# A change to a kernel

A Trainium2 kernel in raw Bass. Each change is traced through the code before it is run; then its result is given, and at the end why.

## The inputs

From the reference program:

~~~python
D_MODEL = 2048
BATCH = 1
SEQ = 256
DEPTH = 1
POOL_WINDOWS = (2, 4, 8, 16)
POOL_GROUPS = 4
POOL_GROUP_DIM = D_MODEL // 16
POOL_WIDTH = POOL_GROUPS * POOL_GROUP_DIM
GDN_HEAD_DIM = 128
GDN_HEADS = (3 * D_MODEL // 8) // GDN_HEAD_DIM
GDN_WIDTH = GDN_HEADS * GDN_HEAD_DIM
GDN_CONV = 4
GDN_CHUNK = 64
LRU_BLOCK_DIM = 128
LRU_WIDTH = D_MODEL - POOL_WIDTH - GDN_WIDTH
LRU_BLOCKS = LRU_WIDTH // LRU_BLOCK_DIM
LRU_CONV = 4
LRU_C = 8.0
IN_SIZES = (POOL_WIDTH, GDN_WIDTH, GDN_WIDTH, GDN_WIDTH, GDN_WIDTH, GDN_HEADS, GDN_HEADS, LRU_WIDTH, LRU_WIDTH)
IN_COLS = POOL_WIDTH + 4 * GDN_WIDTH + 2 * GDN_HEADS + 2 * LRU_WIDTH
D_FF = 3 * D_MODEL
FFN_CONV = 3
EPS = 1e-6
DEPTH_2 = 2
CHUNK = 64
Q_BLOCK = 128
N_BRANCH = 3
BRANCH_WIDTH = D_MODEL // 2
A_NOPE = 128
A_ROPE = 64
A_V = 128
A_HEADS = BRANCH_WIDTH // A_V
A_Q_RANK = D_MODEL // 4
A_KV_RANK = D_MODEL // 8
A_ROPE_THETA = 10000.0
B_DK = 64
B_DV = 128
B_HEADS = BRANCH_WIDTH // B_DV
B_ROT = B_DK // 4
def setup_inputs(seed=0):
    out = dict(first_inputs(seed))
    for name, value in second_inputs(seed + 1).items():
        if name != "x":
            out[name + "_2"] = value
    return out
def setup_inputs(seed=0):
    import zlib
    import numpy as np
    out = dict(_drawn_inputs(seed))
    spreads = {}
    factors = {'norm1_w': 3.225,
     'pool_b': 8.0,
     'gdn_norm_w': 5.776,
     'lru_conv_b': 2.809,
     'lru_ba': 8.0,
     'lru_bx': 8.0,
     'norm2_w': 3.378,
     'g_pre_2': 4.1,
     'a_g_cq_2': 8.0,
     'a_g_ckv_2': 8.0,
     'a_g_q_2': 8.0,
     'a_g_k_2': 8.0,
     'b_g_q_2': 8.0,
     'b_g_k_2': 8.0,
     'b_g_sub_2': 8.0,
     'c_g_q_2': 8.0,
     'c_g_k_2': 8.0,
     'c_rel_bias_2': 4.687}
    for name, (base, spread) in spreads.items():
        noise = np.random.default_rng([zlib.crc32(name.encode()), seed]).standard_normal(out[name].shape)
        drawn = base * np.exp(spread * noise) if base else spread * noise
        out[name] = jnp.asarray(drawn.astype(out[name].dtype))
    for name, factor in factors.items():
        out[name] = (out[name] * factor).astype(out[name].dtype)
    return out
~~~

## The kernel

This version passes the check below. Parts that the changes do not touch are left out, as marked.

~~~python
from contextlib import ExitStack
import concourse.bass as bass
import numpy as np
from concourse import mybir
F32 = mybir.dt.float32
F32R = mybir.dt.float32r
ALU = mybir.AluOpType
ACT = mybir.ActivationFunctionType
LN_EXP = "natural_log_exp_and_others"
GELU_TANH = "gelu_apprx_tanh_and_others"
SIGMOID = "sigmoid_and_others"
P = 128
# ... lines 13 to 80 left out
def build_program(nc, t, out):
    with ExitStack() as ctx:
# ... lines 83 to 105 left out
        bank = [ctx.enter_context(nc.psum_tensor(f"bank{i}", [P, 512], F32)) for i in range(2)]
# ... lines 107 to 282 left out
        pd, py = sig, pre
# ... lines 284 to 1303 left out
def hybrid_layers(nc, t, out, ctx, S, g):
# ... lines 1305 to 1308 left out
    bank, m, sqx, tn, rn, mid = (g[k] for k in ("bank", "m", "sqx", "tn", "rn", "mixed"))
# ... lines 1310 to 1313 left out
    with ExitStack() as scope:
# ... lines 1315 to 1375 left out
        def walk(eng, l, pair_body, head_body, comb_body, latents, pair_hooks, pair_tail, head_hooks, head_tail, table):
# ... lines 1377 to 1379 left out
            def later_pair(i):
                def hooks(k):
                    pair_tail(l, i - 2, k)
                    pair_hooks(l, i - 1, k)
                return hooks
# ... lines 1385 to 1391 left out
            def later_head(br, two, e):
                def hooks(k):
                    head_hooks(l, br, two - 1 + e, 1 - e, k)
                    head_tail(l, br, two - 1, e, k)
                return hooks
            def last_head(br, i):
                def hooks(k):
                    if k % 2 == 0:
                        step = 2 * (i % 2) + k // 2
                        if i < 2:
                            later_head(br, pairs, 0)(step)
                        else:
                            head_tail(l, br, pairs - 1, 1, step)
                return hooks
# ... lines 1406 to 1543 left out
        def _(act):
# ... lines 1545 to 1593 left out
            def out_hi(T, slot):
                act.wait_ge(S["o_gated"], T + 1)
                act.activation(mid[:, slot, 0:SEQ], oy[:, :].unsqueeze(1), ACT.Copy).then_inc(S["hi_out"], 1)
            def pair_hooks(l, j, k):
                T, pair = head_no(l, BR_A, 2 * j), l * (NH // 2) + j
                if k == ("mid", 0):
# ... lines 1600 to 1643 left out
            def pair_body(l, i, hooks):
                n, pair = base(l) + L_A + i, l * (NH // 2) + i
                T = head_no(l, BR_A, 2 * i)
                for b in range(4):
                    cols = {1: UQ, 2: HALF}.get(b, UNIT)
                    hooks(("front", b))
# ... lines 1650 to 1652 left out
                    hooks(("mid", b))
                    split_hi_part(act, n + (b + 1) // 4, (b + 1) % 4, 1, cols)
                    hooks(b)
# ... lines 1656 to 1681 left out
            def head_body(l, br, two, e, hooks):
                i = 2 * two + e
                n, T = base(l) + (L_B, L_C)[br - 1] + i, head_no(l, br, i)
                for b in range(4):
                    hooks(("front", b))
                    split_hi_part(act, n + (b + 1) // 4, (b + 1) % 4, 0)
                    hooks(("mid", b))
                    split_hi_part(act, n + (b + 1) // 4, (b + 1) % 4, 1)
                    hooks(b)
# ... lines 1691 to 1707 left out
            def comb_body(l, br, i, hooks, split_y=False):
                n = base(l) + L_COMB[br] + i
                for b in range(4):
                    split_hi(act, n + (b + 1) // 4, (b + 1) % 4, (HALF, UNIT)[b % 2])
                    hooks(b)
# ... lines 1713 to 1720 left out
                if split_y:
                    act.wait_ge(S["y_done"], l * 2 * KT + KT + 2 * i + 2)
                    act.activation(mid[:, bass.ds(2 * i + 8, 2), 0:SEQ], y[:, bass.ds(2 * i, 2), :], ACT.Copy).then_inc(S["y_hi"], 1)
            for l in range(NL):
# ... lines 1725 to 1739 left out
                def latent_hi(part):
                    at, n = LATENT[part]
                    act.wait_ge(S["lat_n"], 7 * l + at + n)
                    act.activation(mid[:, LAT + at:LAT + at + n, 0:SEQ], y[:, 8 + at:8 + at + n, :], ACT.Copy).then_inc(S["lat_hi"], 1)
# ... lines 1744 to 1772 left out
                for c in range(2):
                    act.activation(mid[:, 4 * c:4 * c + 4, 0:SEQ], y[:, 8 + 4 * c:12 + 4 * c, :], ACT.Copy).then_inc(S["y_hi"], 1)
# ... lines 1775 to 1788 left out
        def _(dve):
# ... lines 1790 to 1807 left out
            def rotate(T, B):
                dve.wait_ge(S["score1"], B)
                dve.wait_ge(S["qk_n"], 2 * T + 2)
                dve.memset(stat[:, 3, 2:3], 0.0)
                dve.stream_shuffle(rs, rope, B_PARTNERS).then_inc(S["b_rot"], 1)
                dve.wait_ge(S["b_rot"], B + 1)
                dve.tensor_tensor(rs, rs, sin_b.unsqueeze(1).broadcast_to([P, 2, SEQ]), ALU.mult).then_inc(S["b_sin"], 1)
                dve.tensor_tensor(rope, rope, cos_b.unsqueeze(1).broadcast_to([P, 2, SEQ]), ALU.mult).then_inc(S["b_cos"], 1)
                dve.wait_ge(S["b_sin"], B + 1)
                dve.wait_ge(S["b_cos"], B + 1)
                for k, r in enumerate((slice(0, 64), slice(64, P))):
                    dve.tensor_tensor(qk[r, k, :], rope[r, 0, :], rs[r, 0, :], ALU.add).then_inc(S["b_rope"], 1)
                dve.tensor_tensor(qk[:, 2, :], rope[:, 1, :], rs[:, 1, :], ALU.add).then_inc(S["b_rope"], 1)
            def maxima(br, T, B):
                dve.wait_ge(S["p_tr"], T)
                for c in range(2 if br == BR_B else 1):
                    cnt = B if c else T
                    dve.wait_ge(S[f"score{c}"], cnt + 1)
                    if br == BR_C:
                        dve.wait_ge(S["bias_ok"], B + 1)
                    msk = bias_t if br == BR_C else mask
                    dve.memset(stat[:, 3, c:c + 1], 0.0)
                    for k, (a, b) in enumerate(((0, P), (P, 3 * P))):
                        ins = dve.tensor_tensor_reduce(sc[:, c, a:b], m[3 + c][:, a:b], msk[:, a:b], 1.0, -3.0e38, ALU.add,
                                                       ALU.max, stat[:, 2, 2 * c + k:2 * c + k + 1])
                        ins.then_inc(S[f"max{c}"], 1)
                    dve.wait_ge(S[f"max{c}"], 2 * cnt + 2)
                    dve.tensor_scalar(stat[:, 0, 2 * c:2 * c + 2], stat[:, 2, 2 * c:2 * c + 2], -1.0, None, ALU.mult).then_inc(S[f"neg_max{c}"], 1)
            def divide(br, T, B):
                dve.wait_ge(S["prob0"], 2 * T + 2)
                if br == BR_B:
                    dve.wait_ge(S["prob1"], 2 * B + 2)
                nstat = 4 if br == BR_B else 2
                dve.reciprocal(stat[:, 2, 0:nstat], stat[:, 1, 0:nstat]).then_inc(S["recip"], 1)
                dve.wait_ge(S["recip"], T + 1)
                if br == BR_B:
                    dve.tensor_scalar(stat[:, 2, 2:4], stat[:, 2, 2:4], lam[:, 4:5], None, ALU.mult).then_inc(S["b_lam"], 1)
                    dve.wait_ge(S["b_lam"], B + 1)
                for k, (a, b) in enumerate(((0, P), (P, 3 * P))):
                    dve.tensor_scalar(sc[:, 0, a:b], sc[:, 0, a:b], stat[:, 2, k:k + 1], None, ALU.mult).then_inc(S["p_norm"], 1)
                if br == BR_B:
                    dve.wait_ge(S["p_norm"], 2 * T + 2)
                    for k, (a, b) in enumerate(((0, P), (P, 3 * P))):
                        dve.scalar_tensor_tensor(sc[:, 0, a:b], sc[:, 1, a:b], stat[:, 2, 2 + k:3 + k], sc[:, 0, a:b],
                                                 ALU.mult, ALU.add).then_inc(S["b_diff"], 1)
            def out_low(B):
                dve.wait_ge(S["b_hi"], B + 1)
                dve.tensor_tensor(osq_r[:, SEQ:2 * SEQ], osq, osq_r[:, 0:SEQ].bitcast(F32), ALU.subtract).then_inc(S["b_low"], 1)
            def gate_out(br, T, B, e):
                o = m[2] if br == BR_A and e == 0 else m[5]
                dve.wait_ge(S["o_mm"], T + 1)
                dve.wait_ge(S["lo_out"], T)
                dve.wait_ge(S["hi_out"], T)
                if br == BR_B:
                    dve.wait_ge(S["b_rs"], B + 1)
                    dve.scalar_tensor_tensor(oy[:, :], o[:, 0:SEQ], gq[:, 4:5], ors, ALU.mult, ALU.mult).then_inc(S["b_on"], 1)
                    dve.wait_ge(S["b_on"], B + 1)
                dve.wait_ge(S["z_silu"], T + 1)
                dve.tensor_tensor(oy[:, :], oy[:, :] if br == BR_B else o[:, 0:SEQ], zs[:, e, :], ALU.mult).then_inc(S["o_gated"], 1)
            def out_lo(T, slot):
                dve.wait_ge(S["hi_out"], T + 1)
                dve.wait_ge(S["o_gated"], T + 1)
                dve.tensor_tensor(mid[:, slot, SEQ:2 * SEQ], oy[:, :].unsqueeze(1), mid[:, slot, 0:SEQ].bitcast(F32),
                                  ALU.subtract).then_inc(S["lo_out"], 1)
            def pair_turn(pair):
                dve.wait_ge(S["qr_n"], pair + 1)
                dve.memset(stat[:, 3, 2:3], 0.0)
                dve.stream_shuffle(rope[:, 1, :], rope[:, 0, :], A_PARTNERS).then_inc(S["qr_rot"], 1)
                dve.wait_ge(S["qr_rot"], pair + 1)
                dve.tensor_tensor(rope[:, 1, :], rope[:, 1, :], sin_a, ALU.mult).then_inc(S["qr_s"], 1)
                dve.tensor_tensor(rope[:, 0, :], rope[:, 0, :], cos_a, ALU.mult).then_inc(S["qr_s"], 1)
            def pair_rope(pair):
                dve.wait_ge(S["qk_zero"], 1)
                dve.wait_ge(S["qr_s"], 2 * pair + 2)
                for k, r in enumerate((slice(0, 64), slice(64, P))):
                    dve.tensor_tensor(qk[r, k, :], rope[r, 0, :], rope[r, 1, :], ALU.add).then_inc(S["qr_rope"], 1)
            def pair_hooks(l, j, k):
                T, pair = head_no(l, BR_A, 2 * j), l * (NH // 2) + j
                if k == ("mid", 0):
                    norm(l, BR_A, T, None, 0)
# ... lines 1888 to 1899 stand in the diff
            def pair_tail(l, j, k):
                T = head_no(l, BR_A, 2 * j)
                if k == 0:
                    out_lo(T, place(BR_A, 2 * j))
                    gate_out(BR_A, T + 1, None, 1)
                elif k == 1:
                    out_lo(T + 1, place(BR_A, 2 * j + 1))
            def head_hooks(l, br, two, e, k):
                j = 2 * two + e
                T, B = head_no(l, br, j), b_no(l, j)
                if k == 0:
                    norm(l, br, T, B, 0)
                    if e == 1:
                        z_one(T - 1, 0)
                        z_one(T, 1)
                    if br == BR_B:
                        rotate(T, B)
                elif k == 2:
                    maxima(br, T, B)
                    if br == BR_B:
                        divide(br, T, B)
                elif k == 3 and br == BR_C:
                    divide(br, T, B)
            def head_tail(l, br, two, e, k):
                j = 2 * two + e
                T, B = head_no(l, br, j), b_no(l, j)
                if k == 1 and br == BR_B:
                    out_low(B)
                elif k == 2:
                    gate_out(br, T, B, e)
                elif k == 3:
                    out_lo(T, place(br, j))
            def pair_body(l, i, hooks):
                n, pair = base(l) + L_A + i, l * (NH // 2) + i
                for b in range(4):
                    hooks(("front", b))
                    if b in (1, 2):
                        at_least(dve, "z_silu", head_no(l, BR_A, 2 * i))
# ... lines 1938 to 1950 stand in the diff
                    elif b == 3:
                        dve.wait_ge(S["qr_rs"], pair + 1)
                        dve.wait_ge(S["qr_pre"], pair + 1)
                        dve.scalar_tensor_tensor(rope[:, 0, :], pre[:, 2, :], gq[:, 1:2], ors, ALU.mult, ALU.mult).then_inc(S["qr_n"], 1)
                        pair_turn(pair)
            def head_body(l, br, two, e, hooks):
                i = 2 * two + e
                n, T = base(l) + (L_B, L_C)[br - 1] + i, head_no(l, br, i)
                for b in range(4):
                    hooks(("front", b))
                    split_lo_part(dve, n + (b + 1) // 4, (b + 1) % 4, 0)
                    hooks(("mid", b))
                    split_lo_part(dve, n + (b + 1) // 4, (b + 1) % 4, 1)
                    hooks(b)
                    if b < 2:
                        first_b = br == BR_B and isinstance(i, int) and i == 0 and b == 0
                        dve.wait_ge(S["qk_n"], 2 * T - 2 if first_b else 2 * T)
                    elif e == 0:
                        continue
                    else:
                        dve.wait_ge(S["z_silu"], T - 1)
                    dve.wait_ge(S["unit_done"], 4 * n + b + 1)
                    scaled(dve, pre[:, (0, 3, 7, 8)[b], :], bank[b % 2]).then_inc(S[f"bank{b % 2}"], 2 - e)
            def comb_body(l, br, i, hooks, split_y=False):
                n = base(l) + L_COMB[br] + i
                for b in range(4):
                    split_lo(dve, n + (b + 1) // 4, (b + 1) % 4, (HALF, UNIT)[b % 2])
                    hooks(b)
                    s = b // 2
                    if b % 2 == 0:
                        dve.wait_ge(S["bank1"], 2 * (n - N_FIRST) + s - 1)
                        evict(dve, n, b, sg[:, s, :])
                        continue
                    if shares_unit(br, i):
                        dve.wait_ge(S["gate_e"], shared_gate_no(l, br, i, s) + 1)
                        dve.tensor_scalar(sg[:, s, :], sg[:, s, :], 1e18, 1.0, ALU.min, ALU.add).then_inc(S["gate_1p"], 1)
                    dve.wait_ge(S["gate_sig"], gate_no(l, br, i, s) + 1)
                    dve.wait_ge(S["unit_done"], 4 * n + b + 1)
                    j = bass.ds(2 * i + s, 1)
                    if br == BR_A:
                        dve.tensor_tensor(y[:, j, :], sg[:, s, :].unsqueeze(1), bank[1][:, 0:SEQ].unsqueeze(1), ALU.mult).then_inc(S["bank1"], 1)
                    else:
                        dve.tensor_tensor(yt[:, s, :], sg[:, s, :], bank[1][:, 0:SEQ], ALU.mult).then_inc(S["bank1"], 1)
                        dve.wait_ge(S["bank1"], 2 * (n - N_FIRST) + s + 1)
                        dve.tensor_tensor(y[:, j, :], y[:, j, :], yt[:, s, :].unsqueeze(1), ALU.add).then_inc(S["y_done"], 1)
                if split_y:
                    dve.wait_ge(S["y_done"], l * 2 * KT + KT + 2 * i + 2)
                    dve.wait_ge(S["y_hi"], 6 * l + i + 1)
                    two = bass.ds(2 * i + 8, 2)
                    dve.tensor_tensor(mid[:, two, SEQ:2 * SEQ], y[:, bass.ds(2 * i, 2), :], mid[:, two, 0:SEQ].bitcast(F32),
                                      ALU.subtract).then_inc(S["y_lo"], 1)
            for l in range(NL):
                n0 = base(l)
                def gains():
                    dve.wait_ge(S["v2_in"], 16)
                    dve.wait_ge(S["lam0_in"], 16)
                    for k, (name, scale) in enumerate((("aq_n", A_SCALE), ("aq_r", A_SCALE), ("bq", B_SCALE), ("cq_h", C_SCALE))):
                        dve.tensor_scalar(gq[:, k:k + 1], vec(l, name), scale, None, ALU.mult).then_inc(S["gq"], 1)
                    dve.tensor_scalar(gq[:, 4:5], vec(l, "bsub"), lam0[:, l, 1:2], None, ALU.mult).then_inc(S["gq"], 1)
                    lv = vec(l, "lam")
                    dve.tensor_tensor(lam[:, 0:2], lv[:, 0:4:2], lv[:, 1:4:2], ALU.mult).then_inc(S["lam_p"], 1)
                def lambdas():
                    dve.wait_ge(S["lam_e"], l + 1)
                    dve.tensor_tensor(lam[:, 4:5], lam[:, 3:4], lam[:, 2:3], ALU.subtract).then_inc(S["lam_d"], 1)
                    dve.wait_ge(S["lam_d"], 2 * l + 1)
                    dve.tensor_tensor(lam[:, 4:5], lam[:, 4:5], lam0[:, l, 0:1], ALU.subtract).then_inc(S["lam_d"], 1)
                    dve.wait_ge(S["lam_d"], 2 * l + 2)
                def latent_normed(part):
                    dve.wait_ge(S["lat_rs"], 3 * l + part + 1)
                    gains_of = (vec(l, "cq"), vec(l, "ckv"), vec(l, "ak_r"))[part]
                    at, n = LATENT[part]
                    for k in range(n):
                        dve.scalar_tensor_tensor(y[:, 8 + at + k, :], y[:, at + k, :], gains_of[:, k:k + 1], lat_rs[:, part, :],
                                                 ALU.mult, ALU.mult).then_inc(S["lat_n"], 1)
                def latent_lo(part):
                    at, n = LATENT[part]
                    two = slice(LAT + at, LAT + at + n)
                    dve.wait_ge(S["lat_hi"], 2 * l + part + 1)
                    dve.wait_ge(S["lat_n"], 7 * l + at + n)
                    dve.tensor_tensor(mid[:, two, SEQ:2 * SEQ], y[:, 8 + at:8 + at + n, :], mid[:, two, 0:SEQ].bitcast(F32),
                                      ALU.subtract).then_inc(S["lat_lo"], 1)
                for b in range(8):
                    n = n0 + b // 4
                    split_lo(dve, n0 + (b + 1) // 4, (b + 1) % 4, {5: HALF, 6: HALF}.get(b, UNIT))
                    if b == 0:
                        if l == 0:
                            final_factor()
                        dve.wait_ge(S["norm_r"], 2 * l + 9)
                    elif b == 1:
                        gains()
                    elif b == 5:
                        lambdas()
                        dve.wait_ge(S["rn_tr"], l + 1)
# ... lines 2044 to 2072 left out
                for c in range(2):
                    dve.wait_ge(S["y_hi"], 6 * l + c + 5)
                    dve.tensor_tensor(mid[:, 4 * c:4 * c + 4, SEQ:2 * SEQ], y[:, 8 + 4 * c:12 + 4 * c, :],
                                      mid[:, 4 * c:4 * c + 4, 0:SEQ].bitcast(F32), ALU.subtract).then_inc(S["y_lo"], 1)
# ... lines 2077 to 2095 left out
        def _(pe):
            def lat(first, n):
                return lambda k: (mid[:, LAT + first + k % n, 0:SEQ], mid[:, LAT + first + k % n, SEQ:2 * SEQ])
# ... lines 2099 to 2206 left out
            def pair_body(l, i, hooks):
                n, pair = base(l) + L_A + i, l * (NH // 2) + i
                for b in range(4):
                    hooks(b)
# ... lines 2211 to 2239 left out
            def head_body(l, br, two, e, hooks):
                n = base(l) + (L_B, L_C)[br - 1] + 2 * two + e
                for b in range(4):
                    hooks(b)
# ... lines 2244 to 2250 left out
            def comb_body(l, br, i, hooks, split_y=False):
                n = base(l) + L_COMB[br] + i
                for b in range(4):
                    hooks(b)
# ... lines 2255 to 2260 left out
                    unit(pe, n, b, of(mid, SLOT[br]), [(bank[1][:, 0:SEQ], 0, 8, True, True)])
            for l in range(NL):
# ... lines 2263 to 2305 left out
                def split_parts(k):
                    k = (k + 8) % KT
                    return mid[:, k, 0:SEQ], mid[:, k, SEQ:2 * SEQ]
# ... lines 2309 to 2423 left out
~~~

## The check

Each version is built for the chip and then run in the instruction-level simulator with its race detector on. The run must end, and the outputs must be finite and agree with the reference within bounds. A version can fail by a data race, a semaphore race, a deadlock, NaN or inf, wrong values, a read of memory that it has not written, or a refusal by the build. The simulator fills memory that was never written with NaN and refuses most reads of bytes that still belong to an earlier tile.

## Change 1, to the kernel above

~~~diff
--- before.py
+++ after.py
@@ -1888,12 +1888,12 @@
                     pair_rope(pair)
                 elif k == ("front", 1):
                     maxima(BR_A, T, None)
-                elif k == ("mid", 1):
+                elif k == ("ahead", 1):
                     divide(BR_A, T, None)
                     norm(l, BR_A, T + 1, None, 1)
                 elif k == ("front", 2):
                     maxima(BR_A, T + 1, None)
-                elif k == ("mid", 2):
+                elif k == ("ahead", 2):
                     divide(BR_A, T + 1, None)
                 elif k == 3:
                     gate_out(BR_A, T, None, 0)
@@ -1938,13 +1938,14 @@
                         evict(dve, n, b - 1, pre[:, 7 + b - 1, :])
                     if b < 3:
                         cols = {1: UQ, 2: HALF}.get(b, UNIT)
+                        hooks(("ahead", b))
                         split_lo_part(dve, n, b + 1, 0, cols)
                         hooks(("mid", b))
                         split_lo_part(dve, n, b + 1, 1, cols)
                         hooks(b)
                     else:
+                        hooks(b)
                         split_lo_part(dve, n + 1, 0, 0)
-                        hooks(b)
                         split_lo_part(dve, n + 1, 0, 1)
                     if b in (1, 2):
                         z_one(head_no(l, BR_A, 2 * i + b - 1), b - 1)
~~~

### Trace

1. The diff, hunk by hunk.
 - Hunk 1, DVE `pair_hooks`: the key of `divide(BR_A, T, None)` plus `norm(l, BR_A, T + 1, None, 1)` changes from `("mid", 1)` to `("ahead", 1)`. It touches `stat`, `sc`, `qk`, and `recip`, `p_norm`, `qk_n`.
 - Hunk 1, second part: the key of `divide(BR_A, T + 1, None)` changes from `("mid", 2)` to `("ahead", 2)`.
 - Hunk 2, DVE `pair_body`: `hooks(("ahead", b))` is added for b = 0, 1, 2, ahead of `split_lo_part(dve, n, b + 1, 0, cols)`.
 - Hunk 2, b = 3: `hooks(b)` moves ahead of `split_lo_part(dve, n + 1, 0, 0)`; it reaches `gate_out(BR_A, T, None, 0)`, touching `oy`, `m[2]`, `o_gated`.

2. Values. `BRANCH_WIDTH` = 1024 and `A_V` = 128 give 8 heads of branch A, 4 pairs. In layer 0, taking heads as numbered from 0, pair j owns T = 2j and 2j+1, and the first B head has T = 8. `later_pair(i)` calls `pair_hooks(l, i - 1, k)`: the attention work of a pair runs one body late. Body i = 1 works pair 0, body i = 2 works pair 1, body i = 3 works pair 2 (T = 4, 5).

3. Middle trip, body i = 2, b = 1, T = 2. The order becomes `("front", 1)`: `maxima(BR_A, 2, None)`; `("ahead", 1)`: `divide`, which waits `prob0` >= 6; then the low split of unit (n, 2). Can ACT need that low part before its exponentials? ACT's split and probability lines are left out, so this cannot be closed from its text. The data side does close: `dve.wait_ge(S["prob0"], 2 * T + 2)` precedes the reciprocal and the in-place scaling of `sc`, and `recip` orders the use of `stat[:, 2]`.

4. b = 3 of the same body. `gate_out(BR_A, 2, None, 0)` waits `o_mm` >= 3, `lo_out` >= 2, `hi_out` >= 2, `z_silu` >= 3. All these waits travel with the call. The two split parts keep their mutual order. Only one low part is delayed, and no printed line makes one of those four counts depend on it.

5. Who works pair 3 (T = 6, 7)? `later_pair` at i = 3 reaches only pair 2, so pair 3 must be worked by the bodies after the pair loop. The selector for that transition (lines 1385 to 1391) is left out. Printed lines still constrain it: `head_body` calls `hooks(("front", b))`, `hooks(("mid", b))` and `hooks(b)`, while `head_hooks` and `head_tail` test only integer k. Tuple keys in `head_body` therefore serve `pair_hooks` of the last pair.

6. This is confirmed by a wait count. In `head_body`, `first_b` makes B head 0 at b = 0 wait `qk_n` >= 2T - 2 = 14, and at b = 1 wait `qk_n` >= 2T = 16. Two increments per head is the pace used by `rotate` (`2 * T + 2`). So at b = 0 of B head 0, heads 0 to 6 are normed, and head 7 is normed between that point and the wait at b = 1. In the old code that is `norm(l, BR_A, T + 1, None, 1)` with T = 6, under key `("mid", 1)`, called by `head_body` at b = 1.

7. Is the new key delivered there? The diff adds `hooks(("ahead", b))` only in `pair_body`; the printed DVE `head_body` goes from `hooks(("front", b))` directly to `split_lo_part(..., 0)`, then `hooks(("mid", b))`. Neither `("mid", 1)` nor `("mid", 2)` now matches anything in DVE `pair_hooks`. Thus `divide` of T = 6, `norm` of T = 7 and `divide` of T = 7 are never emitted.

8. Following it by hand on DVE, B head 0:
 - b = 0: `norm` of T = 6 through `("mid", 0)`, `qk_n` = 14; the wait for 14 is met.
 - b = 1: `maxima(BR_A, 6, None)`, no divide, no norm, both splits, `hooks(1)`, then `dve.wait_ge(S["qk_n"], 16)`.
 - `qk_n` stays at 14. The later norms stand after this wait on the same queue, so none can raise it.
 PE also lacks normalized probabilities for T = 6: `p_norm` stops at 12, since its next increments belonged to the lost `divide`. A stall through `p_tr` or `o_mm` may come around the same place. Each is the same kind of failure.

9. Weighing. The lost calls leave DVE waiting on a count nobody supplies, on every schedule, before any output is complete. The moved `gate_out` and the earlier `divide` in ordinary pair bodies show no fault in the printed lines. The only reservation is the unseen transition selector, which would have to translate `("mid", b)` into `("ahead", b)`; the `qk_n` counts and unused tuple keys argue that it simply forwards k. The forecast is a hang at the first B head of layer 0.

Verdict before the run: it deadlocks (chance of passing: 5 in 100).

### Result

The version deadlocked.

~~~text
DeadlockException: Deadlock detected!
simulate(): machine quiescent with 22 timeline(s) still parked — deadlock:
  Core 0: DVE waits for an instruction of its own.
  The program has branches, so an instruction said to be still to come may never run.
  Core 0: DVE is stuck at I-12845 (EventSemaphore, just before kernel.py:173): qk_n (Sem146) is 14 and must be >= 16. DVE I-12873 (TensorScalarPtr, kernel.py:1806) would add 1, but comes 19 instructions after this wait, on the same engine; 41 more instructions would add to it.
  Core 0: PL is stuck at I-8517 (TensorTensor, kernel.py:1504): bank1 (Sem118) is 12 and must be >= 13. ACT I-10911 (Activation, kernel.py:1672) would add 1, but comes 699 instructions after I-9474, where ACT is stuck; 88 more instructions would add to it.
  Core 0: ACT is stuck at I-9474 (EventSemaphore, just before kernel.py:1562): bank1 (Sem118) is 12 and must be >= 13. DVE I-12846 (TensorTensor, kernel.py:173) would add 2, but comes 1 instruction after I-12845, where DVE is stuck; 88 more instructions would add t
~~~

## Trying a fix

Steps 7 and 8 found it: DVE's `head_body` never calls `("ahead", b)`. The message's DVE line, `qk_n` 14 against 16, is step 8's wait after `hooks(1)`. ACT and PL wait for `bank1` 13, behind the eviction that follows. The new key must be called there too.

~~~diff
--- before.py
+++ after.py
@@ -1960,4 +1960,5 @@
                 for b in range(4):
                     hooks(("front", b))
+                    hooks(("ahead", b))
                     split_lo_part(dve, n + (b + 1) // 4, (b + 1) % 4, 0)
                     hooks(("mid", b))
~~~

The added call emits `divide` and `norm` for the last pair, so `qk_n` reaches 16 before the wait at b = 1. Head hooks ignore the tuple, and `comb_body` passes integers only, so `last_head` is safe. The risk is a new cycle: `divide` now waits for `prob0` before the low split. The run passed the pair bodies in that order, which weighs for a pass; the left-out selector probably forwards the key. Chance of passing: 88 in 100.

The patched version passed the check.

The pass confirms that the left-out selector forwards `("ahead", b)`, which the forecast only guessed at with "probably forwards the key", and that the earlier wait for `prob0` closes no cycle in the simulated run. It was not run on a chip. The patch cures the fault: it emits the lost calls, adds no wait beyond those inside them and gives up no part of the change. No run tested the moved `hooks(b)` at b = 3 alone. The printed lines show no second place to mend.

## Why change 1 failed

The rule comes from the code: a hook runs only where its caller passes the key that the hook tests. Before the change, `("mid", 1)` and `("mid", 2)` were safe because DVE `pair_body` and `head_body` both call `hooks(("mid", b))`, so the last pair was served as well. The unmet count is in the program, so a chip would hang as well (not run); the Trainium skill's page on debugging hangs names unsatisfiable semaphore waits as a cause.

The trace in hindsight. The forecast was right, by the real cause. Step 7 decided it, and step 8 gave the exact wait. Both hold, and so do the counts for `p_norm` (2 × 6 = 12) and, in step 3, for `prob0` (2 × 2 + 2 = 6). Steps 5 and 6 inferred from keys and counts that the left-out selector forwards tuple keys into B head 0; the result and the one-line repair bear this out. Steps 3 and 4 left the ACT side and the moved `gate_out` open; the patched version keeps both moves, so they did not break the check, which settles nothing about the chip. The PE stall in step 8 was offered only as possible, and the printed part of the message does not show it.

To carry over. When a software-pipelined kernel renames or adds a hook key, list every body that drives that hook, including the bodies after the loop that finish its last trip, and count the increments still due at the first wait there.
